# A change to a kernel

A Trainium2 kernel in raw Bass. Each change is traced through the code before it is run; then its result is given, and at the end why.

## The inputs

From the reference program:

~~~python
D_MODEL = 1024
BATCH = 1
SEQ = 512
DEPTH = 1
D_MIX = D_MODEL
CONV_CH = D_MIX // 2
CONV_WIDTH = 31
FOX_HEADS = 8
FOX_HEAD_DIM = 64
FOX_WIDTH = FOX_HEADS * FOX_HEAD_DIM
Q_BLOCK = 128
N_MEM = 256
MEM_HEADS = 4
MEM_HEAD_DIM = 128
MEM_INNER = MEM_HEADS * MEM_HEAD_DIM
D_FF = 4 * D_MODEL
EPS = 1e-6
NEG_INF = -1e30
IN_COLS = 2 * CONV_CH + 3 * FOX_WIDTH + FOX_HEADS
DEPTH_2 = 2
N_MIXERS = 2
N_MLA_LAYERS = (DEPTH_2 + 1) // N_MIXERS
N_HYENA_LAYERS = DEPTH_2 // N_MIXERS
MLA_HEADS = 8
QK_NOPE_DIM = 128
QK_ROPE_DIM = 64
V_HEAD_DIM = 128
Q_LORA_RANK = 384
KV_LORA_RANK = 256
MLA_IN_DIM = Q_LORA_RANK + KV_LORA_RANK + QK_ROPE_DIM
ROPE_THETA = 10000.0
HYENA_ORDER = 2
HYENA_EMB_DIM = 33
HYENA_FILTER_WIDTH = 64
HYENA_FAST_DECAY = 0.3
HYENA_SLOW_DECAY = 1.5
HYENA_TARGET = 1e-2
SHORT_CONV_WIDTH = 3
D_FF_2 = 2816
FFN_CONV_WIDTH = 3
NORM_EPS = 1e-5
RMS_EPS = 1e-6
DEEPNORM_ALPHA = (2.0 * DEPTH_2) ** 0.25
DEEPNORM_BETA = (8.0 * DEPTH_2) ** -0.25
def setup_inputs(seed=0):
    out = dict(first_inputs(seed))
    for name, value in second_inputs(seed + 1).items():
        if name != "x":
            out[name + "_2"] = value
    return out
def setup_inputs(seed=0):
    import zlib
    import numpy as np
    out = dict(_drawn_inputs(seed))
    spreads = {}
    factors = {'mla_g_q_2': 8.0,
     'mla_g_kv_2': 8.0,
     'hy_freq_2': 4.566,
     'hy_d_bias_2': 4.884,
     'ln1_b_2': 2.675}
    for name, (base, spread) in spreads.items():
        noise = np.random.default_rng([zlib.crc32(name.encode()), seed]).standard_normal(out[name].shape)
        drawn = base * np.exp(spread * noise) if base else spread * noise
        out[name] = __import__('jax').numpy.asarray(drawn.astype(out[name].dtype))
    for name, factor in factors.items():
        out[name] = (out[name] * factor).astype(out[name].dtype)
    return out
~~~

## The kernel

This version passes the check below. Parts that the changes do not touch are left out, as marked.

~~~python
from contextlib import ExitStack
import numpy as np
import concourse.bass as bass
from concourse import mybir
F = mybir.dt.float32
R = mybir.dt.float32r
I32 = mybir.dt.int32
ALU = mybir.AluOpType
ACT = mybir.ActivationFunctionType
AX = mybir.AxisListType.X
S = 512
D = 1024
ALPHA = float(np.float32((2.0 * 2) ** 0.25))
MAGIC = 12582912.0
TWO_PI = 6.283185307179586
C1 = 6.28125
C2 = 0.0019350051879882812
C3 = TWO_PI - C1 - C2
TURN = 6.283185
# ... lines 20 to 26 stand in the diff
PCOLS = [("g_mix_pre", 8), ("g_mix_post", 8), ("g_mem_pre", 8), ("g_mem_post", 8), ("g_memkv", 8),
         ("g_mlp_pre", 8), ("g_mlp_post", 8), ("conv_w", 124), ("conv_b", 4), ("cln_g", 4), ("cln_b", 4),
# ... lines 29 to 35 stand in the diff
    _at += _w
NPC = _at
CHUNKS = [
    ("dft_cs", 0, 2048), ("dft_kx", 0, 256), *[("win_ag", i, 2048) for i in range(4)], *[("win_v", i, 2048) for i in range(2)],
    *[("win_qk", i, 2048) for i in range(4)], *[("w_mk", i, 2048) for i in range(2)],
# ... lines 41 to 68 left out
    def then_inc(self, sem, n):
        return self
QUIET = Quiet()
class Values:
# ... lines 73 to 76 left out
    def up(self, sem, *names, by=1):
        n = self.count[id(sem)] = self.count.get(id(sem), 0) + by
        for name in names:
            self.value[name] = (sem, n)
        return sem, by
    def now(self, sem):
        return sem, self.count.get(id(sem), 0)
    def at(self, *name):
        if not self.final:
            return None, 0
        return self.value[name]
class Lane:
    def __init__(self, eng):
        self.eng, self.passed = eng, {}
    def wait_ge(self, sem, value):
        if self.eng is None or self.passed.get(id(sem), 0) >= value:
            return
        self.eng.wait_ge(sem, value)
        self.passed[id(sem)] = value
    def mm(self, out, lhs, rhs, start, stop, shared=False):
        if self.eng is None:
            return QUIET
        if shared:
            return self.eng.matmul(out, lhs, rhs, start=start, stop=stop, skip_group_check=True)
        return self.eng.matmul(out, lhs, rhs, start=start, stop=stop)
    def mm3(self, out, lh, ll, rh, rl, start, stop, shared=False):
        self.mm(out, ll, rh, start, False, shared)
        self.mm(out, lh, rl, False, False, shared)
        return self.mm(out, lh, rh, False, stop, shared)
    def turn(self, out, src, ident):
        return QUIET if self.eng is None else self.eng.transpose(out, src, ident)
    def act(self, out, src, fn, scale=1.0, bias=0.0, total=None):
        if self.eng is None:
            return QUIET
        if total is not None:
            return self.eng.activation(out, src, fn, bias=bias, scale=scale, accum_out=total)
        if fn == ACT.Copy:
            return self.eng.activation(out, src, fn, scale=scale)
        return self.eng.activation(out, src, fn, scale=scale, bias=bias)
    def copy(self, out, src, scale=1.0):
        return self.act(out, src, ACT.Copy, scale)
    def tt(self, out, a, b, op):
        return QUIET if self.eng is None else self.eng.tensor_tensor(out, a, b, op)
    def ts(self, out, a, s1, s2, o1, o2=None):
        if self.eng is None:
            return QUIET
        if s2 is None:
            return self.eng.tensor_scalar(out, a, s1, None, o1)
        return self.eng.tensor_scalar(out, a, s1, s2, o1, o2)
    def stt(self, out, a, s, b, o1, o2):
        if self.eng is None:
            return QUIET
        return self.eng.scalar_tensor_tensor(out=out, in0=a, scalar=s, in1=b, op0=o1, op1=o2)
    def low(self, out, src, high):
# ... lines 131 to 138 stand in the diff
        return QUIET if self.eng is None else self.eng.tensor_copy(out, src)
    def dma(self, dst, src):
        return QUIET if self.eng is None else self.eng.dma_start(dst, src)
class Ring:
    def __init__(self, n):
        self.n, self.order, self.slot, self.before = n, [], {}, {}
    def add(self, *name):
        k = len(self.order)
        self.slot[name] = k % self.n
        self.before[name] = self.order[k - self.n] if k >= self.n else None
# ... lines 149 to 193 left out
def build(nc, t):
# ... lines 195 to 200 left out
    with es:
        psum = [es.enter_context(nc.psum_tensor(f"ps{i}", [128, 512], F)) for i in range(8)]
        acc, act_tile, dve_tile, pool_tile = sem("acc"), sem("act_tile"), sem("dve_tile"), sem("pool_tile")
# ... lines 204 to 209 left out
        for name in ("par", "idt", "mk", "zf", "f1", "fw", "dec", "wf", "e0", "e000", "e001", "e010", "e011",
                     "tri", "mem", "pos", "swap", "xs", "xl0", "xl1",
                     *[f"x{k}" for k in range(8)], *[f"aug{q}{g}" for q in range(4) for g in range(2)],
                     *[f"out{k}" for k in range(8)]):
            land[name] = sem("c_" + name)
        V = Values()
        up, at, now = V.up, V.at, V.now
        ring = temporaries()
        bank_of, earlier = {}, {}
        X = sb("X", 0, [128, 8, 512])
# ... lines 220 to 229 left out
        SM = sb("SM", 77, [128, 256])
# ... lines 231 to 250 left out
        QH = sb("QH", A + 32, [128, 4, 512], R)
        QL = sb("QL", A + 40, [128, 4, 512], R)
        KH = sb("KH", A + 48, [128, 4, 512], R)
        KL = sb("KL", A + 56, [128, 4, 512], R)
# ... lines 255 to 260 left out
        QA = sb("QA", A + 109, [128, 2, 512], R)
        KA = sb("KA", A + 113, [128, 2, 512], R)
# ... lines 263 to 313 left out
        PA = sb("PA", A + 88, [128, 4, 512])
# ... lines 315 to 331 left out
        def par(name, i=0, p=slice(0, 128)):
            c = POFF[name] + i
            return PAR[p, c:c + 1]
        def place(n):
            return W3[n] if n in THIRD else (WH[n % 2], WL[n % 2])
        def bank(*group):
            return psum[bank_of[group]]
        def sums_of(nb, *group):
            return bank(*group)[:, 0:SUMW * nb:SUMW]
        def tmp(*name):
            return TMP[ring.slot[name]]
        def blk(i):
            return slice(128 * i, 128 * i + 128)
# ... lines 345 to 360 left out
        def logits(h, i):
            c = 128 if i == 1 else 0
            return bank("fs", h, max(i, 1))[:, c:c + 128 * (i + 1)]
        def turned(j):
            return slice((0, 512, 896)[j], (512, 896, 1280)[j])
        def tensor_program(pe):
# ... lines 367 to 394 left out
            def column_sum(parts, nb=4, first=0):
                for group, ap, need, freed, done in parts:
                    ps = bank(*group) if group in begun else open_bank(*group, hold=True)
                    pe.wait_ge(*at(*need))
                    for b in range(nb):
                        ins = pe.mm(ps[:, SUMW * b:SUMW * b + SUMW], ap[:, blk(first + b)], ONE[:, 0:SUMW],
                                    group not in begun and b == 0,
                                    done is not None, shared=True)
# ... lines 403 to 423 left out
            def total(*group, ap, need, hold=False):
                ps = open_bank(*group, hold=hold)
                pe.wait_ge(*at(*need))
                pe.mm(ps[:], ONE[:], ap, True, True).then_inc(*up(acc, group))
            def gemm(group, chunks, KT, MT, operand, need, after=None, between=None, base=0, head=True, within=None,
                     halves=None, tail=None):
                def step(ps, m, k, wh, wl, h=None, *sub):
                    col = (k * MT + m) * 128
                    pe.wait_ge(*at(*need(k), *sub))
# ... lines 433 to 491 left out
            for l in range(3):
                for c in range(2):
# ... lines 494 to 502 left out
                    pe.mm(ps[0:64, 0:256], lhs, rhs, True, True).then_inc(*up(acc, ("mlp", l, c)))
            def make_h(sgn, o, c, rb):
                for q in (rb, 2 + rb):
# ... lines 506 to 509 left out
                    pe.mm3(ps[:], H3H[:, blk(q)], H3L[:, blk(q)], WPH[:, w:w + 512], WPL[:, w:w + 512],
                           True, True).then_inc(*up(acc, ("h", sgn, o, q, c)))
            def spectrum(n, o, kind, part, nm, between=None):
                wh, wl = chunk(n)
                for c in range(2):
                    for m in range(nm):
                        ps = open_bank("sp", o, kind, m, c)
                        for kt in range(2):
# ... lines 518 to 520 left out
                            ins = pe.mm3(ps[:], wh[:, col:col + 128], wl[:, col:col + 128], HPH[:, part, q, half(c)],
# ... lines 522 to 540 left out
            for k in range(8):
                pe.wait_ge(*at("hn", 0, k))
                ins = pe.mm3(ps[0:8, :], FH[:, 8 * k:8 * k + 8], FL[:, 8 * k:8 * k + 8], *feat(k), k == 0, k == 7)
            ins.then_inc(*up(acc, ("f",)))
            column_sum([(("xcol",), DG, ("xacc", 7), None, ("xcol",))])
            spread("rs", 0, slot=4)
            def turn_f(n):
                if n == 0:
                    ps = open_bank("ft_")
                    pe.wait_ge(*at("fs_"))
                    for b in range(4):
                        ins = pe.turn(ps[:, 8 * b:8 * b + 8], FZ[:, blk(b)], IDT[0:8, 0:8])
# ... lines 553 to 563 left out
            for k in range(4):
                ins = pe.mm(ps[0:8, 128 * k:512], SM[:, 128 + 8 * k:136 + 8 * k], DG[:, 0:512 - 128 * k], k == 0, k == 3)
# ... lines 566 to 568 left out
            for c, n in enumerate(CH["win_v"]):
                wh, wl = chunk(n)
                for b in range(4):
                    for k in range(4):
                        kk = 4 * c + k
                        ins = pe.mm3(vb[b][:], HH[:, kk, blk(b)], HL[:, kk, blk(b)], wh[:, 512 * k:512 * k + 512],
# ... lines 575 to 579 left out
            def qk_tile(n):
# ... lines 581 to 584 left out
                for k in range(8):
                    col = (2 * k + n % 2) * 128
                    ins = pe.mm3(ps[:], wh[:, col:col + 128], wl[:, col:col + 128], *feat(k), k == 0, k == 7)
                ins.then_inc(*up(acc, ("qk", n), *[("w_used", CH["win_qk"][n // 2])] * (n % 2)))
            def fox_s(h):
                pb, j, ab, g = 64 * (h % 2), h // 2, 32 * (h % 4), h // 4
                hd = slice(pb, pb + 64)
                for i in (0, 2, 3):
                    open_bank("fs", h, max(i, 1))
# ... lines 594 to 610 stand in the diff
                for j in range(4):
                    if j < 3:
                        ps = open_bank("ft", h, j)
                    for i in range(j, 4):
                        pe.wait_ge(*at("pn", h, i))
                        c = 256 if j == 3 else 128 * (i - j)
# ... lines 617 to 619 left out
            def fox_pv(h):
                ps = open_bank("fo", h)
                for j in range(4):
# ... lines 623 to 625 left out
                    ins = pe.mm3(ps[:, 128 * j:512], VH[:, j, blk(h // 2)], VL[:, j, blk(h // 2)], PTH[:, q], PTL[:, q],
                                 j == 0, j == 3, shared=True)
                ins.then_inc(*up(acc, ("fo", h)))
            def mem_k(c):
                n = CH["w_mk"][c]
                wh, wl = chunk(n)
                for m in range(2):
                    ps = open_bank("mk", 2 * c + m)
                    for k in range(8):
                        col = (2 * k + m) * 128
                        pe.wait_ge(*at("hm", k))
                        ins = pe.mm3(ps[:, 0:256], wh[:, col:col + 128], wl[:, col:col + 128], HMH[k], HML[:, k, :],
# ... lines 638 to 644 left out
            for h in range(8):
# ... lines 646 to 648 left out
                if h == 6:
                    column_sum([(("cq2",), CO2[:, 0, :], ("c2acc", 3), None, ("cq2",))])
                    spread("mr", slot=28, nb=2)
# ... lines 652 to 655 left out
                if h == 5:
                    total("cmu", ap=DG[:], need=("cacc", 3))
                    close("co", 0)
                    close("co", 1)
                    column_sum([(("ms",), MSQ[:, 0, :], ("msum", 1), None, ("ms",))], nb=2)
                if h == 6:
                    spread("crs", slot=20)
            mem_k(1)
            def cat_tile(k):
                return feat(k) if k < 4 else (QH[:, k - 4, :], QL[:, k - 4, :])
            def post(s, name):
# ... lines 667 to 672 left out
                spread("rps", s, slot=12)
# ... lines 674 to 676 left out
            for c, n in enumerate(CH["w_mv"]):
                wh, wl = chunk(n)
                for b in range(2):
                    for k in range(4):
                        kk = 4 * c + k
                        ins = pe.mm3(vb[b][:], HMH[kk][:, blk(b)], HML[:, kk, blk(b)], wh[:, 512 * k:512 * k + 512],
# ... lines 683 to 687 left out
            def mem_q(n):
# ... lines 689 to 691 left out
                for k in range(8):
                    col = (2 * k + n % 2) * 128
                    pe.wait_ge(*at("hn", 1, k))
                    ins = pe.mm3(ps[:], wh[:, col:col + 128], wl[:, col:col + 128], *feat(k), k == 0, k == 7)
                ins.then_inc(*up(acc, ("mq", n), *[("w_used", w)] * (n % 2)))
            def mem_s(h):
                for i in range(4):
# ... lines 699 to 703 left out
                    ins = pe.mm3(ps[:, c:c + 256], QMH[:, h, blk(i)], QML[:, h, blk(i)], KMH[:, h, :], KML[:, h, :],
# ... lines 705 to 707 left out
            def mem_t(h):
                for j in range(2):
                    ps = open_bank("mt", h, j)
                    for i in range(4):
                        pe.wait_ge(*at("mp", h, i))
                        ins = pe.turn(ps[:, blk(i)], PM[h % 2][:, i, blk(j)], IDT[:])
# ... lines 714 to 780 left out
            def swap(*group, src, need):
                ps = open_bank(*group)
                pe.wait_ge(*at("swap"))
                pe.wait_ge(*at(*need))
                pe.mm(ps[:], SWAP[:], src, True, True).then_inc(*up(acc, group))
# ... lines 786 to 831 left out
            def mla_s(h):
                p, hh = h // 2, h % 2
                for i in range(4):
# ... lines 835 to 841 left out
                    pe.mm(ps[:], QR[hh][:, blk(i)], KRH[:], False, True).then_inc(*up(acc, ("ls", h, i)))
# ... lines 843 to 1008 left out
        def scalar_program(act):
# ... lines 1010 to 1019 left out
            def out(*names):
                return up(act_tile, *names)
            def high(dst, src, name, scale=1.0):
                act.copy(dst, src, scale).then_inc(*out((*name, "hi")))
# ... lines 1024 to 1078 left out
            def x_high(k):
# ... lines 1080 to 1083 left out
                if ring.before["xs", k] is not None:
                    act.wait_ge(*at("tf", *ring.before["xs", k]))
                act.act(tmp("xs", k)[:], X[:, k, :], ACT.Square, ROOT_D).then_inc(*out(("xsq", k)))
            for o in range(2):
# ... lines 1088 to 1099 left out
                for c in range(2):
                    for m in range(4):
                        stage(o, "s", m, c)
                        if o == 1 and 4 * c + m < 6:
                            x_high(4 * c + m + 2)
                        if o == 0 and m in (0, 2):
                            h_high(0, 1, c, m // 2)
# ... lines 1107 to 1115 stand in the diff
            def scale_out(name):
                act.wait_ge(*at("rs", name))
                if name == 0:
                    act.wait_ge(*at("e010"))
# ... lines 1120 to 1122 left out
            root(("xcol",), 0, "eps6")
# ... lines 1124 to 1128 left out
            act.wait_ge(*now(act_tile))
            act.act(e1, e1, ACT.Exp, -1.0).then_inc(*out())
            act.wait_ge(*now(act_tile))
            act.act(e1, e1, ACT.Ln, 1.0, par("one")).then_inc(*out(("ln",)))
# ... lines 1133 to 1141 left out
            act.wait_ge(*now(act_tile))
# ... lines 1143 to 1150 left out
            for b in range(4):
                act.wait_ge(*at("v", b))
                act.wait_ge(*at("inv", "xs"))
                act.act(VH[:, b, :], bank("v", b)[:], ACT.Identity, SM[:, 4 + b:5 + b]).then_inc(*out(("vv", b, "hi")))
            def qk_high(n):
# ... lines 1156 to 1160 left out
                high((KH if n % 2 else QH)[:, n // 2, :], tmp("qk", n)[:], ("k" if n % 2 else "q", n // 2))
            def expo(group, dst, nk, scale, slot, *need):
                h, i = group[1:]
                act.wait_ge(*at("max", *group))
                for name in need:
                    act.wait_ge(*at(*name))
                act.act(dst, bank(*group)[:, 0:nk], ACT.Exp, scale, SM[:, slot + i:slot + i + 1],
                        SM[:, slot + 4 + i:slot + 5 + i]).then_inc(*out(("exp", *group), ("free", *group)))
            def fox_exp(h):
                for i in range(4):
                    s = 32 * (h % 2) + 160 + i
                    act.wait_ge(*at("max", "fs", h, i))
                    if h:
                        act.wait_ge(*at("ft", h - 1, 2))
                    else:
                        for q in range(4):
                            for g in range(2):
                                act.wait_ge(*at("aug", q, g))
                    act.act(PP[:, POFS[i]:POFS[i] + 128 * (i + 1)], logits(h, i), ACT.Exp, 1.0, SM[:, s:s + 1],
                            SM[:, s + 4:s + 5]).then_inc(*out(("exp", "fs", h, i), *[("free", "fs", h, i)] * (i > 0)))
            def fox_norm(h):
                for i in range(4):
                    s, p = 32 * (h % 2) + 168 + i, PP[:, POFS[i]:POFS[i] + 128 * (i + 1)]
                    act.wait_ge(*at("rcp", "fs", h))
                    act.wait_ge(*at("exp", "fs", h, i))
# ... lines 1186 to 1193 left out
            def fox_high(h):
                hd = slice(64 * (h % 2), 64 * (h % 2) + 64)
                act.wait_ge(*at("fo", h))
                high(QH[hd, h // 2, :], bank("fo", h)[hd, :], ("cat", 4 + h // 2) if h % 2 else ("att", h))
# ... lines 1198 to 1209 left out
            for h in range(8):
                fox_turned(h)
                if h == 6:
                    root(("cq2",), 16, "eps6")
# ... lines 1214 to 1219 left out
                if h == 7:
                    for j in range(4):
# ... lines 1222 to 1224 left out
                        act.wait_ge(*now(act_tile))
# ... lines 1226 to 1283 left out
            def mem_exp(h):
                slot = 32 * (h % 2) + 160
                for i in range(4):
# ... lines 1287 to 1289 left out
                    act.act(PM[h % 2][:, i, :], bank("ms_", h, i // 2)[:, 256 * (i % 2):256 * (i % 2) + 256], ACT.Exp,
                            SM[:, 20 + i:21 + i], SM[:, slot + i:slot + i + 1], SM[:, slot + 4 + i:slot + 5 + i]).then_inc(
# ... lines 1292 to 1311 left out
            root(("st", 1), 0, "eps6")
# ... lines 1313 to 1336 left out
            root(("ys", 2), 8, "eps6")
            post(2, Y2, "g_mlp_pre", ("mq", 3))
            def down_high(group, k, *need):
                act.wait_ge(*at(group, "mid", k))
                for x in need:
# ... lines 1342 to 1355 left out
            for c, n in enumerate(CH["w_up"]):
                weights(n + 1)
                if c == 1:
                    root(("st", 2), 0, "eps6")
# ... lines 1360 to 1363 left out
            root(("ys", 3), 8, "eps6")
# ... lines 1365 to 1369 left out
            act.wait_ge(*now(act_tile))
            act.act(CS[:], AN2[:], ACT.Sin, -1.0, par("halfpi")).then_inc(*out(("cosine",)))
# ... lines 1372 to 1375 left out
            for c, n in enumerate(CH["mla_in"]):
                weights(n + 1)
                for m in (2 * c, 2 * c + 1):
# ... lines 1379 to 1384 left out
                        act.wait_ge(*at("tf", *ring.before["cq", i]))
                        act.act(tmp("cq", i)[:], bank("mi", m)[:], ACT.Square, (384.0 if i < 3 else 256.0) ** -0.5).then_inc(
                            *out(("cqsq", i), ("free", "mi", m)))
                    else:
# ... lines 1389 to 1395 stand in the diff
            q_high(2)
            weights(CH["uq"][0])
            root(("cvs",), 16, "eps6")
            act.wait_ge(*at("rkt"))
# ... lines 1400 to 1406 left out
            def nope(p):
                weights(CH["uq"][p] + 1)
                for m in range(2):
                    act.wait_ge(*at("uq", p, m))
                    if p:
                        act.wait_ge(*at("ls", 2 * p - 1, 3))
# ... lines 1413 to 1415 left out
            def rotated(p):
                act.wait_ge(*at("rqt", p))
                for m in range(2):
                    hd = slice(64 * m, 64 * m + 64)
                    high(QR[m][hd, :], tmp("rq", p)[hd, :], ("qr", p, m))
# ... lines 1421 to 1432 left out
                    act.wait_ge(*at("v2", p, b))
                    if p:
                        act.wait_ge(*at("lo", 2 * p - 1))
                    high(V2H[:, 2 * b:2 * b + 2, :], bank("v2", p, b)[:].rearrange("p (a c) -> p a c", a=2), ("vl", p, b))
# ... lines 1437 to 1443 stand in the diff
                    act.act(PA[:, i, :], PA[:, i, :], ACT.Identity, SM[:, s:s + 1]).then_inc(*out(("lp", h, i)))
            def mla_turned(h):
                for j in range(4):
                    act.wait_ge(*at("lt", h, j))
# ... lines 1448 to 1480 left out
            def deep_root(d, c):
                v = SM[:, 24:28] if c is None else SM[:, 24 + 2 * c:26 + 2 * c]
                act.wait_ge(*at("var", d, c))
                act.act(v, v, ACT.Sqrt, 1.0, par("eps5")).then_inc(*out(("sd", d, c)))
# ... lines 1485 to 1609 left out
        def vector_program(dve):
            taps = [0]
            def out(*names):
                return up(dve_tile, *names)
# ... lines 1614 to 1618 left out
            def low(dst, src, hi, name, *names):
                dve.wait_ge(*at(*name, "hi"))
                dve.low(dst, src, hi).then_inc(*out(name, *names))
# ... lines 1622 to 1624 left out
            def inverse(sums, slot, names, nb=4):
                dve.wait_ge(*at("root", *sums))
                dve.recip(SM[:, slot + 4:slot + 4 + nb], SM[:, slot:slot + nb]).then_inc(*out(*names))
            dve.fill(ONE[:], 1.0).then_inc(*out(("ones",)))
            dve.wait_ge(*at("f1"))
            dve.ts(SM[0:64, 196:197], SM[0:64, 195:196], 1.0 / TWO_PI, None, ALU.mult).then_inc(*out())
            def reduce_angle(arg, P, *names):
                kq = TMP[4][0:P, :]
                dve.wait_ge(*now(dve_tile))
                dve.ts(kq, arg, 1.0 / TWO_PI, MAGIC, ALU.mult, ALU.add).then_inc(*out())
                dve.wait_ge(*now(dve_tile))
                dve.ts(kq, kq, MAGIC, None, ALU.subtract).then_inc(*out())
                for c in (C1, C2, C3):
                    dve.wait_ge(*now(dve_tile))
                    dve.stt(arg, kq, -c, arg, ALU.mult, ALU.add).then_inc(*out())
                dve.wait_ge(*now(dve_tile))
                dve.ts(arg, arg, PI_IN, -PI_IN, ALU.min, ALU.max).then_inc(*out(*names))
            def layer(l):
                for c in range(2):
                    p = slice(256 * c, 256 * c + 256)
                    arg, kq = bank("mlp", l, c)[0:64, 0:256], TMP[4][0:64, p]
                    dve.wait_ge(*now(dve_tile))
                    dve.wait_ge(*at("mlp", l, c))
                    dve.ts(arg, arg, SM[0:64, 192 + l:193 + l], SM[0:64, 196:197], ALU.add, ALU.mult).then_inc(*out())
                    dve.wait_ge(*now(dve_tile))
                    dve.ts(kq, arg, MAGIC, None, ALU.add).then_inc(*out())
                    dve.wait_ge(*now(dve_tile))
# ... lines 1652 to 1670 left out
            def h_mirror(n):
# ... lines 1672 to 1674 left out
                dve.tt(b[:], b[:], DEC[:, 2 + rb, half(c)], ALU.mult).then_inc(*out(("hd", n)))
            def h_sum(n):
                sgn, o, c, rb = UNITS[n]
                dve.wait_ge(*at("hd", n))
# ... lines 1679 to 1713 left out
            inverse(("xcol",), 0, [("inv", "xs"), ("col", "rs", 0)])
# ... lines 1715 to 1718 left out
            bf = PAR[:, POFF["b_forget"]:POFF["b_forget"] + 8]
# ... lines 1720 to 1726 left out
            db = POFF["d_bias"]
# ... lines 1728 to 1731 left out
            dve.ts(SM[:, 96:128], SM[:, 32:64], 0.0, None, ALU.min).then_inc(*out())
            dve.wait_ge(*now(dve_tile))
            dve.wait_ge(*at("ln"))
            dve.tt(SM[:, 128:160], SM[:, 96:128], SM[:, 64:96], ALU.subtract).then_inc(*out(("lf",)))
            def convolve(n, upto):
                while n and taps[0] < len(TAPS) and TAPS[taps[0]][0] <= upto:
                    j, w = TAPS[taps[0]]
                    taps[0] += 1
                    n -= 1
                    sums = bank("co", j % 2)[:]
                    if w == 0:
                        dve.wait_ge(*at("u0"))
                        dve.wait_ge(*at("u", j))
                        if j < 2:
                            dve.wait_ge(*at("free", *earlier["co", j]))
                        else:
                            dve.wait_ge(*at("tap", j - 2, 30))
                        dve.ts(sums, U[:, j, 0:512], par("conv_w", 31 * j), par("conv_b", j), ALU.mult,
                               ALU.add).then_inc(*out(("tap", j, 0)))
                    elif w < 30:
                        dve.wait_ge(*at("tap", j, w - 1))
                        dve.stt(sums, U[:, j, w:w + 512], par("conv_w", 31 * j + w), sums, ALU.mult,
                                ALU.add).then_inc(*out(("tap", j, w)))
                    else:
                        dve.wait_ge(*at("tap", j, 29))
                        dve.stt(CO[:, j, :], U[:, j, 30:542], par("conv_w", 31 * j + 30), sums, ALU.mult,
                                ALU.add).then_inc(*out(("tap", j, 30), *[("free", "co", j % 2)] * (j > 1)))
            def gated(j):
# ... lines 1760 to 1764 left out
                convolve(6, j - 1)
# ... lines 1766 to 1769 left out
                convolve(6, j)
# ... lines 1771 to 1775 left out
            for b in range(4):
                convolve(4, 3)
            for b in range(4):
# ... lines 1779 to 1781 left out
                convolve(2, 3)
            def qk_out(n):
# ... lines 1784 to 1787 left out
                vacant("qk", n)
                dve.stt(tmp("qk", n)[:], bank("qk", n)[:], 1.0 if n % 2 else 0.125, RS[:], ALU.mult, ALU.mult).then_inc(
                    *out(("qkt", n), ("free", "qk", n)))
                if n % 2:
# ... lines 1792 to 1799 stand in the diff
                dve.wait_ge(*at(*group))
                dve.rmax(mx, bank(*group)[:, 0:nk]).then_inc(*out())
                dve.wait_ge(*now(dve_tile))
                dve.ts(mx, mx, scale, -1.0, ALU.mult, ALU.mult).then_inc(*out(("max", *group)))
                dve.wait_ge(*at("exp", *group))
                dve.recip(SM[:, slot + 8 + i:slot + 9 + i], SM[:, slot + 4 + i:slot + 5 + i]).then_inc(
                    *out(("rcp", *group)))
            def fox_max(h):
# ... lines 1808 to 1819 stand in the diff
                dve.recip(SM[:, s + 4:s + 8], SM[:, s:s + 4]).then_inc(*out(("rcp", "fs", h)))
            def fox_low(h):
                hd = slice(64 * (h % 2), 64 * (h % 2) + 64)
                low(QL[hd, h // 2, :], bank("fo", h)[hd, :], QH[hd, h // 2, :],
# ... lines 1824 to 1839 left out
            for h in range(8):
# ... lines 1841 to 1843 left out
                if h < 7:
# ... lines 1845 to 1848 left out
                    convolve(3, 3)
# ... lines 1850 to 1852 left out
                convolve(7, 3)
# ... lines 1854 to 1862 left out
                if h == 4:
                    convolve(200, 3)
# ... lines 1865 to 1877 left out
            def post(s, Y, g, g2):
                inverse(("ys", s), 8, [("col", "rps", s)])
                dve.wait_ge(*at("free", *earlier["yp", s]))
                for k in range(10):
# ... lines 1882 to 1893 left out
                    if k == 0:
                        dve.wait_ge(*at("xr", s, 0))
                        if g2 is None:
                            dve.cast(HH[:, 0, :], X[:, 0, :]).then_inc(*out(("hn", s, 0, "hi")))
                        else:
                            dve.ts(HH[:, 0, :], X[:, 0, :], par(g2), None, ALU.mult).then_inc(*out(("hn", s, 0, "hi")))
                    if k == 0 or k > 2:
                        j = max(k - 2, 0)
                        dve.wait_ge(*at("hn", s, j, "hi"))
                        if g2 is None:
# ... lines 1904 to 1907 left out
            def add_squares(s, Y, start=1, end=7):
                for k in range(start, end + 1):
                    dve.wait_ge(*at("hsq", s, k))
                    if k > 1:
                        dve.wait_ge(*now(dve_tile))
# ... lines 1913 to 1930 left out
            def mem_rcp(h):
# ... lines 1932 to 1935 left out
                for i in (2, 3):
                    p = PM[h % 2][:, i, :]
                    dve.ts(p, p, SM[:, s + 8 + i:s + 9 + i], None, ALU.mult).then_inc(*out(("mp", h, i)))
# ... lines 1939 to 1952 left out
            dve.ts(SM[:, 24:28], SM[:, 4:8], -MEM_SCALE, None, ALU.mult).then_inc(*out())
            dve.ts(SM[:, 20:24], SM[:, 4:8], MEM_SCALE, None, ALU.mult).then_inc(*out(("mscale",)))
# ... lines 1955 to 1978 left out
            for n in range(32):
# ... lines 1980 to 1984 left out
                dve.wait_ge(*now(dve_tile))
# ... lines 1986 to 1994 left out
            dve.wait_ge(*now(dve_tile))
            dve.ts(ANG[:], ANG[:], par("inv"), None, ALU.mult).then_inc(*out())
            reduce_angle(ANG[:], 128, ("angle",))
            dve.wait_ge(*at("sine"))
            dve.ts(SN[:], SN[:], par("sgn"), None, ALU.mult).then_inc(*out(("tab",)))
            def normed(name, group, k, src, g, hi, lo, ready, last):
                dve.wait_ge(*at(group))
                vacant(name, k)
                dve.stt(tmp(name, k)[:], src, par(g, k), bank(group)[:], ALU.mult, ALU.mult).then_inc(
# ... lines 2004 to 2014 left out
            inverse(("cqs",), 8, [("col", "nq")])
# ... lines 2016 to 2018 left out
            def rope(plain, copied, swapped, dst, name):
# ... lines 2020 to 2025 left out
                dve.wait_ge(*now(dve_tile))
# ... lines 2027 to 2036 left out
            def turn_q(p):
                vacant("rq", p)
                if p:
                    dve.wait_ge(*at("ls", 2 * p - 1, 3))
                rope(("uq", p, 2), ("qrs", p), ("qx", p), tmp("rq", p)[:], ("rqt", p))
            def rotated(p):
                for m in range(2):
                    hd, other = slice(64 * m, 64 * m + 64), slice(64 - 64 * m, 128 - 64 * m)
                    low(QR[m][other, :], tmp("rq", p)[hd, :], QR[m][hd, :], ("qr", p, m), *[("tf", "rq", p)] * m)
# ... lines 2046 to 2049 left out
                for b in range(2):
                    low(V2L[:, 2 * b:2 * b + 2, :], bank("v2", p, b)[:].rearrange("p (a c) -> p a c", a=2),
                        V2H[:, 2 * b:2 * b + 2, :], ("vl", p, b), ("free", "v2", p, b))
            def mla_max(h):
                slot = 32 * (h % 2) + 160
# ... lines 2055 to 2063 stand in the diff
                dve.recip(SM[:, slot + 4:slot + 8], SM[:, slot:slot + 4]).then_inc(*out(("rcp", "ls", h)))
            def mla_turned(h):
                for j in range(4):
                    low(PAL[:, j, :], bank("lt", h, j)[:], PAH[:, j, :], ("lpt", h, j), ("free", "lt", h, j))
# ... lines 2068 to 2108 left out
            def moments(d, c):
                w, h = (4, 0) if c is None else (2, 2 * c)
                mu, va, sq = [SM[:, i + h:i + h + w] for i in (12, 24, 28)]
                dve.wait_ge(*at("ds", d, c))
                dve.ts(mu, sums_of(w, "ds", d, c), 1.0 / D, None, ALU.mult).then_inc(
                    *out(("col", "mu", d, c), ("free", "ds", d, c)))
                dve.wait_ge(*now(dve_tile))
                dve.tt(sq, mu, mu, ALU.mult).then_inc(*out())
                dve.wait_ge(*now(dve_tile))
                dve.wait_ge(*at("dq", d, c))
                dve.tt(va, sums_of(w, "dq", d, c), sq, ALU.subtract).then_inc(
                    *out(("var", d, c), ("free", "dq", d, c)))
            def deviation(d, c):
                w, h = (4, 0) if c is None else (2, 2 * c)
                dve.wait_ge(*at("sd", d, c))
                dve.recip(SM[:, 20 + h:20 + h + w], SM[:, 24 + h:24 + h + w]).then_inc(*out(("col", "rstd", d, c)))
            def deep_norm(d, group):
# ... lines 2126 to 2151 left out
                for c in range(2):
# ... lines 2153 to 2155 left out
                    for k in range(9):
                        if k < 8:
                            scaled(k, c)
                        if c == 0 and k == 0:
                            dve.wait_ge(*at("xn", d, 0, 0))
                            dve.ts(HH[:, 0, 0:256], X[:, 0, 0:256], par(b), None, ALU.add).then_inc(
# ... lines 2162 to 2174 left out
            def deep_norm_whole(d, split):
# ... lines 2176 to 2187 left out
                for k in range(9):
# ... lines 2189 to 2193 left out
                    if split and k == 0:
                        dve.wait_ge(*at("xn", d, 0))
                        dve.ts(HH[:, 0, :], X[:, 0, :], par(g), par(b), ALU.mult, ALU.add).then_inc(
                            *out(("hn", 4 + d, 0, "hi")))
                        dve.ts(X[:, 0, :], X[:, 0, :], par(g), par(b), ALU.mult, ALU.add).then_inc(*out(("x1", d, 0)))
# ... lines 2199 to 2205 left out
            def ffn(l):
                for n in range(44):
# ... lines 2208 to 2212 left out
                    dve.ts(o, q[:, 0:512], par(cw, 3 * j), None, ALU.mult).then_inc(*out())
                    dve.wait_ge(*now(dve_tile))
                    dve.stt(o, q[:, 1:513], par(cw, 3 * j + 1), o, ALU.mult, ALU.add).then_inc(*out())
                    dve.wait_ge(*now(dve_tile))
# ... lines 2217 to 2236 left out
            for n in range(24):
# ... lines 2238 to 2240 left out
                dve.ts(y[:], q[:, 0:512], par("w_short", 3 * n), None, ALU.mult).then_inc(*out())
                dve.wait_ge(*now(dve_tile))
                dve.stt(y[:], q[:, 1:513], par("w_short", 3 * n + 1), y[:], ALU.mult, ALU.add).then_inc(*out())
                dve.wait_ge(*now(dve_tile))
# ... lines 2245 to 2283 left out
            for o in range(2):
# ... lines 2285 to 2297 left out
                for m in range(8):
# ... lines 2299 to 2308 left out
                    dve.wait_ge(*now(dve_tile))
                    dve.tt(v1, v1, ps[:, 256:512], ALU.add).then_inc(*out())
                    dve.tt(v2, v2, ps[:, 256:512], ALU.subtract).then_inc(*out(("zv", o, m), ("free", "zi", o, m)))
                    if gated_here(o, m):
                        dve.wait_ge(*now(dve_tile))
# ... lines 2314 to 2332 left out
        def pool_program(pool):
# ... lines 2334 to 2347 left out
            def out(*names):
                return up(pool_tile, *names)
# ... lines 2350 to 2382 left out
            def add_up(dst, tile, n, need, name, freed=None, start=1):
                for k in range(start, n + 1):
                    if k > 1:
                        pool.wait_ge(*at(*name, k - 1))
                    pool.wait_ge(*at(*need, 0))
                    pool.wait_ge(*at(*need, k))
# ... lines 2389 to 2401 left out
            pool.fill(QA[:].bitcast(F), 1.0).then_inc(*out(("qa",)))
            pool.fill(KA[:].bitcast(F), 1.0).then_inc(*out(("ka",)))
# ... lines 2404 to 2481 left out
            def z_turn(o, j, *need):
                a, b, tm = VG[0][:, j, 0:256], VG[0][:, j, 256:512], turning(o, j)
                pool.wait_ge(*at(*need))
# ... lines 2485 to 2535 left out
        def sync_program(sp):
            def load(name, dst, src):
                sp.dma(dst, src).then_inc(*up(land[name], (name,), by=16))
# ... lines 2539 to 2595 left out
            for q, (dst, src, row) in enumerate([(QA, CHI, 0), (QA, CLO, 1), (KA, NHI, 2), (KA, NLO, 3)]):
                for g in range(2):
                    sp.dma(dst[row:row + 97:32, g, :].bitcast(F), src[4 * g:4 * g + 4, :].bitcast(F)).then_inc(
# ... lines 2599 to 2603 left out
            sp.wait_ge(*at("fs", 7, 3))
# ... lines 2605 to 2685 left out
def layout(v):
# ... lines 2687 to 2725 left out
        up = v["ffn_w_up_2"][l]
# ... lines 2727 to 2758 left out
    fs = np.zeros((64, 256), f32)
    fs[0:33, 0:64] = v["hy_fw1_2"][0]
    fs[:, 64:128] = v["hy_fw2_2"][0]
    fs[:, 128:192] = v["hy_fw3_2"][0]
    for i, n in enumerate(("hy_fb1_2", "hy_fb2_2", "hy_fb3_2", "hy_freq_2")):
        fs[:, 192 + i] = v[n][0]
    o["fsmall"] = fs
# ... lines 2766 to 2774 left out
    def put(name, x):
        c = x.reshape(-1, 128).T
        p[:, POFF[name]:POFF[name] + c.shape[1]] = c
# ... lines 2778 to 2787 left out
            put(f"{n}{l}", v[f"{n}_2"][l])
    p[:, POFF["b_forget"]:POFF["b_forget"] + 8] = v["b_forget"]
    inv = (1.0 / (np.float32(10000.0) ** (np.arange(0, 64, 2, dtype=f32) / np.float32(64)))).astype(f32)
    p[:, POFF["inv"]] = np.tile(inv, 4)
# ... lines 2792 to 2797 stand in the diff
    return o
def kernel(**inputs):
    import concourse.bacc as _bacc
    from concourse.bass_utils import run_bass_kernel_spmd as _run
# ... lines 2802 to 2814 left out
~~~

## The check

Each version is built for the chip and then run in the instruction-level simulator with its race detector on. The run must end, and the outputs must be finite and agree with the reference within bounds. A version can fail by a data race, a semaphore race, a deadlock, NaN or inf, wrong values, a read of memory that it has not written, or a refusal by the build. The simulator fills memory that was never written with NaN and refuses most reads of bytes that still belong to an earlier tile.

## Change 1, to the kernel above

~~~diff
--- before.py
+++ after.py
@@ -20,7 +20,7 @@
 PI_IN = 3.1415925
 HALF_PI = 1.5707963267948966
 MEM_SCALE = float(128.0 ** -0.5)
-MLA_SCALE = float(192.0 ** -0.5)
+MLA_DIM = 192.0
 ROOT_D = 1.0 / 32
 _EVEN, _ODD = ([(j + c, w) for j in (0, 2) for w in range(31)] for c in range(2))
 TAPS = _EVEN[:12] + [t for pair in zip(_EVEN[12:], _ODD) for t in pair] + _ODD[50:]
@@ -29,7 +29,8 @@
          ("g_q", 3), ("g_kv", 2), ("w_short", 72), ("d_bias", 16), ("ffn_conv0", 132), ("ffn_conv1", 132),
          ("ln1_g0", 8), ("ln1_b0", 8), ("ln2_g0", 8), ("ln2_b0", 8),
          ("ln1_g1", 8), ("ln1_b1", 8), ("ln2_g1", 8), ("ln2_b1", 8), ("b_forget", 8),
-         ("inv", 1), ("sgn", 1), ("one", 1), ("eps6", 1), ("eps5", 1), ("halfpi", 1)]
+         ("inv", 1), ("sgn", 1), ("one", 1), ("eps6", 1), ("eps5", 1), ("halfpi", 1),
+         ("eps6q", 1)]
 POFF, _at = {}, 0
 for _n, _w in PCOLS:
     POFF[_n] = _at
@@ -131,8 +132,12 @@
         return self.tt(out, src, high.bitcast(F), ALU.subtract)
     def recip(self, out, src):
         return QUIET if self.eng is None else self.eng.reciprocal(out, src)
-    def rmax(self, out, src):
-        return QUIET if self.eng is None else self.eng.reduce_max(out, src, AX)
+    def rmax(self, out, src, negate=False):
+        if self.eng is None:
+            return QUIET
+        if negate:
+            return self.eng.reduce_max(out, src, AX, negate=True)
+        return self.eng.reduce_max(out, src, AX)
     def fill(self, out, v):
         return QUIET if self.eng is None else self.eng.memset(out, v)
     def cast(self, out, src):
@@ -594,17 +599,16 @@
                 for i in range(4):
                     nk = 128 * (i + 1)
                     pe.mm(logits(h, i)[:, nk - 128:nk], IDR[:], MKR[:], i != 1, False, True)
+                for q in range(4):
+                    pe.wait_ge(*at("aug", q, g))
+                for i in range(4):
+                    pe.mm(logits(h, i), QA[ab:ab + 4, g, blk(i)], KA[ab:ab + 4, g, 0:128 * (i + 1)], False, False, True)
                 pe.wait_ge(*at("q", j))
                 pe.wait_ge(*at("k", j))
                 for i in range(4):
                     nk = 128 * (i + 1)
-                    pe.mm3(logits(h, i), QH[hd, j, blk(i)], QL[hd, j, blk(i)], KH[hd, j, 0:nk], KL[hd, j, 0:nk],
-                           False, False, True)
-                for q in range(4):
-                    pe.wait_ge(*at("aug", q, g))
-                for i in range(4):
-                    ins = pe.mm(logits(h, i), QA[ab:ab + 4, g, blk(i)], KA[ab:ab + 4, g, 0:128 * (i + 1)], False, True,
-                                True)
+                    ins = pe.mm3(logits(h, i), QH[hd, j, blk(i)], QL[hd, j, blk(i)], KH[hd, j, 0:nk], KL[hd, j, 0:nk],
+                                 False, True, True)
                     if i:
                         ins.then_inc(*up(acc, ("fs", h, i)))
             def fox_t(h):
@@ -1107,9 +1111,9 @@
                         if m == 1 and o == 0 and c == 1:
                             wp_high(1, 1, 0)
                             wp_high(1, 1, 1)
-            def root(sums, slot, eps, nb=4):
+            def root(sums, slot, eps, nb=4, scale=1.0):
                 act.wait_ge(*at(*sums))
-                act.act(SM[:, slot:slot + nb], sums_of(nb, *sums), ACT.Sqrt, 1.0, par(eps)).then_inc(
+                act.act(SM[:, slot:slot + nb], sums_of(nb, *sums), ACT.Sqrt, scale, par(eps)).then_inc(
                     *out(("root", *sums), ("free", *sums)))
             def roots_next():
                 act.act(SM[:, 255:256], par("one"), ACT.Sqrt)
@@ -1389,7 +1393,7 @@
                         act.wait_ge(*at("angle"))
                         act.copy(KRS[:], bank("mi", 0)[:]).then_inc(*out(("krs",)))
                     if m == 3:
-                        root(("cqs",), 8, "eps6")
+                        root(("cqs",), 8, "eps6q", scale=MLA_DIM)
                     if m == 4:
                         q_high(0)
                         q_high(1)
@@ -1437,7 +1441,7 @@
             def mla_exp(h):
                 for i in range(4):
                     need = [("lt", h - 1, 3)] if h else [("kr",), ("krs",)]
-                    expo(("ls", h, i), PA[:, i, :], 512, MLA_SCALE, 32 * (h % 2) + 160, *need)
+                    expo(("ls", h, i), PA[:, i, :], 512, 1.0, 32 * (h % 2) + 160, *need)
                 for i in range(4):
                     s = 32 * (h % 2) + 168 + i
                     act.wait_ge(*at("rcp", "ls", h))
@@ -1792,8 +1796,8 @@
                     low(KL[:, j, :], tmp("qk", n)[:], KH[:, j, :], ("k", j), ("tf", "qk", n))
                 else:
                     low(QL[:, j, :], tmp("qk", n)[:], QH[:, j, :], ("q", j), ("tf", "qk", n))
-                if n < 3:
-                    convolve((7, 6, 3)[n], 3)
+                if n < 2:
+                    convolve((8, 8)[n], 3)
             def maximum(group, nk, scale, slot):
                 i = group[2]
                 mx = SM[:, slot + i:slot + i + 1]
@@ -1808,12 +1812,8 @@
                 s = 32 * (h % 2) + 160
                 for i in range(4):
                     dve.wait_ge(*at("fs", h, max(i, 1)))
-                    dve.rmax(SM[:, s + i:s + i + 1], logits(h, i)).then_inc(*out())
-                    if i:
-                        mx = SM[:, s + (0 if i == 1 else i):s + i + 1]
-                        dve.wait_ge(*now(dve_tile))
-                        dve.ts(mx, mx, -1.0, None, ALU.mult).then_inc(
-                            *out(("max", "fs", h, i), *[("max", "fs", h, 0)] * (i == 1)))
+                    dve.rmax(SM[:, s + i:s + i + 1], logits(h, i), True).then_inc(
+                        *out(*[("max", "fs", h, i)] * (i > 0), *[("max", "fs", h, 0)] * (i == 1)))
             def fox_rcp(h):
                 s = 32 * (h % 2) + 164
                 dve.wait_ge(*at("exp", "fs", h, 3))
@@ -2055,9 +2055,7 @@
                 for i in range(4):
                     mx = SM[:, slot + i:slot + i + 1]
                     dve.wait_ge(*at("ls", h, i))
-                    dve.rmax(mx, bank("ls", h, i)[:]).then_inc(*out())
-                    dve.wait_ge(*now(dve_tile))
-                    dve.ts(mx, mx, MLA_SCALE, -1.0, ALU.mult, ALU.mult).then_inc(*out(("max", "ls", h, i)))
+                    dve.rmax(mx, bank("ls", h, i)[:], True).then_inc(*out(("max", "ls", h, i)))
             def mla_rcp(h):
                 slot = 32 * (h % 2) + 164
                 dve.wait_ge(*at("exp", "ls", h, 3))
@@ -2792,6 +2790,7 @@
     p[:, POFF["sgn"]] = np.where(np.arange(128) % 64 < 32, -1.0, 1.0)
     p[:, POFF["one"]] = 1.0
     p[:, POFF["eps6"]] = 1e-6
+    p[:, POFF["eps6q"]] = 192e-6
     p[:, POFF["eps5"]] = 1e-5
     p[:, POFF["halfpi"]] = HALF_PI
     o["par"] = p
~~~

### Trace

1. Hunks in order.
 - Constants: `MLA_SCALE` becomes `MLA_DIM = 192.0`.
 - `PCOLS`: one column, `eps6q`, appended.
 - `rmax`: optional `negate`.
 - `fox_s`: the QA/KA products move before the Q/K products; banks ("fs", h, 1..3), semaphore `acc`.
 - `root`: a `scale` argument; the "cqs" call passes 192 and `eps6q`, writing SM columns 8..11.
 - `mla_exp`: scale 1.0.
 - `qk_out`: `convolve` counts 7, 6, 3 become 8, 8.
 - `fox_max` and `mla_max`: the separate negation and its self-wait go; SM columns 160.. and 192.. are touched.
 - `layout`: fills `eps6q` with 192e-6.

2. Parameter width. The columns sum as 56 (seven gains), 124 + 12 = 192 in total, 5 for g_q and g_kv (197), 72 (269), 16 (285), 264 (549), 64 (613), 8 (621), 6 (627), and the new one makes 628. Each row is now 2512 bytes, up from 2508. The line that places PAR is left out. Visible buffers sit at whole KiB offsets, and 2508 and 2512 bytes both round up to the same KiB. `POFF` and `NPC` come from the loop, so the appended name moves no earlier offset. The host writes column 627 beside the other constants, and it arrives with `par`.

3. Accumulation in `fox_s`. Does the new first writer clear or add wrongly? For i=0 the mask matmul has start True on columns 0:128 of the bank ("fs", h, 1), which clears that bank's bits. For i=1 start is False, and its mask lands at columns 256:384, where the bits are clear, so it overwrites. The Trainium skill's PSUM page states that a matmul without the first flag overwrites where the bit is clear and adds where it is set. The QA/KA product for i=0 then adds on 0:128. For i=1 it overwrites 128:256 and adds on 256:384. For i=2 it overwrites 0:256 and adds on 256:384; for i=3 it overwrites 0:384 and adds on 384:512. All Q/K products follow with start False and add. No start is issued after data is in place, so each column still receives all its terms.

4. Signals in `fox_s`. `mm3` returns its third matmul, and `ins.then_inc` for i=1,2,3 hangs on that one. The increment named ("fs", h, 1) comes after the i=0 and i=1 products, and the skill says matmuls complete in program order. The last QA/KA products come before it too, so a reader of `logits(h, i)` sees the finished sum. `stop` is True only on the final product of each region, and all of these matmuls pass `shared`.

5. Could PE deadlock by waiting for "aug" earlier? The old order already waited for the same four increments before any "fs" increment. Between the old and new positions there were only the q/k waits and Q/K products without increments. Nothing can have depended on them, so the set of conditions before the first "fs" signal is unchanged. QA/KA for g are read only after all four q waits.

6. `rmax` in `fox_max`. h=0 gives s=160. Trip i=0 writes SM 160 with `out()` unnamed; i=1 writes 161 and names both ("max","fs",0,1) and ("max","fs",0,0); i=2 writes 162; i=3 writes 163. The old i=1 negation covered columns 160:162, so both needed negating; now each reduction negates its own. The exponential of i=0 waits for the value of the i=1 increment, hence after both. For h=7, s=192 and the names follow likewise. Is any value negated twice or not at all? Every i in 0..3 passes True, and the `ts` is gone.

7. Removed self-waits. They protected the read of mx by the negation, which no longer exists. Do later DVE instructions lean on them? `fox_rcp` waits for ("exp","fs",h,3), an ACT instruction behind the last maximum, and `mla_rcp` is the same with "ls". Convolution taps wait by their own names ("tap", j, w-1). `Lane.passed` skips a wait only when one at least as large was really issued, so dropping these makes later waits emit rather than vanish. Reuse of SM 160..163 at h=2 follows the h=0 exponentials, which DVE waited for before its h=0 reciprocal.

8. Operand of the negated reduction: fp32 PSUM in, one SBUF column out, along the free axis, which is legal for VectorE. The Trainium skill does not say how the negate option behaves; the code uses it as a negated result, exactly what the bias of the exponential needs.

9. MLA scale. Old: exp(x/√192 − max/√192). New root: sqrt(192·mean + 192e-6) = √192·sqrt(mean + 1e-6). `inverse(("cqs",), 8, ...)` then yields the reciprocal with a factor 1/√192. `normed` multiplies the q latent by it; the up projection and rotation are linear, so the nope and rope parts both carry it once. KV uses ("cvs",), whose root call keeps scale 1 and `eps6`, so K and V are unscaled. `mla_exp` and `mla_max` then both use scale 1. The factor enters once, epsilon included.

10. Is scale or sign consistent elsewhere? `maximum` keeps its own multiply. Other `root` calls default to 1.0. No printed line still names `MLA_SCALE`.

11. Convolution schedule. Taps before `qk_out`: gated gives 6, 12+6=18, 30, 42; the b loops add 16 and 8, making 66. Old totals: 73, 79, 82; new: 74, 82, 82. Tap (1,30) is at list index 12+2·30+1=73, the 74th tap, so it moves from n=1 to n=0. It needs tap (1,29), already issued. Tap (3,0) is the 76th, in n=1 both ways, and waits for (1,30). The U tiles were finished in `gated`, ahead on the same program. The write of CO row 1 comes slightly sooner; CO's placement line is left out, but row 0 is already written before qk (its tap is the 49th). No wait on a later qk result enters.

12. Weighing. The riskiest new access is the exponential of ("fs", h, 0) reading the bias that an unnamed reduction wrote; it is closed by `*[("max", "fs", h, 0)] * (i == 1)` on the following DVE reduction. The PSUM reorder closes on bit state, and the scale fold closes algebraically. No fault is found in the printed lines; the forecast is that the version passes, with slight doubt over hidden placements.

Verdict before the run: it passes the check (chance of passing: 91 in 100).

### Result

The version passed the check. It also gave the right result on a Trainium2 chip.

## Why change 1 passed

A near version failed with a data race:

~~~text
PsumBankConflict: PSUM bank conflict (core 0): DVE READ(ps7) and the earlier PE WRITE(ps7) both use PSUM bank 7, partitions 0-31, and nothing orders them: the earlier instruction is PE instruction #733 and engine DVE is only synchronized with PE instructions through #730.
Prior Instruction I-7884 :  PE Matmult out=[dt.float32@ps7_set+128:[[512, 128], [1, 256]]] in=[dt.float32r@KH_111_set:[[2048, 64], [1, 256]], dt.float32r@QH_109_set+128:[[2048, 64], [1, 128]]] start_tensor_calc=False stop_tensor_calc=True tile_size=(64, 128) tile_position=(0, 0)  update:S[acc]++1
[cut]
~~~

From that version to this one:

~~~diff
--- before.py
+++ after.py
@@ -608,6 +608,8 @@
                 for i in range(4):
                     nk = 128 * (i + 1)
-                    pe.mm3(logits(h, i), QH[hd, j, blk(i)], QL[hd, j, blk(i)], KH[hd, j, 0:nk], KL[hd, j, 0:nk],
-                           False, True, True).then_inc(*up(acc, ("fs", h, i)))
+                    ins = pe.mm3(logits(h, i), QH[hd, j, blk(i)], QL[hd, j, blk(i)], KH[hd, j, 0:nk], KL[hd, j, 0:nk],
+                                 False, True, True)
+                    if i:
+                        ins.then_inc(*up(acc, ("fs", h, i)))
             def fox_t(h):
                 for j in range(4):
@@ -1810,6 +1812,7 @@
                 s = 32 * (h % 2) + 160
                 for i in range(4):
-                    dve.wait_ge(*at("fs", h, i))
-                    dve.rmax(SM[:, s + i:s + i + 1], logits(h, i), True).then_inc(*out(("max", "fs", h, i)))
+                    dve.wait_ge(*at("fs", h, max(i, 1)))
+                    dve.rmax(SM[:, s + i:s + i + 1], logits(h, i), True).then_inc(
+                        *out(*[("max", "fs", h, i)] * (i > 0), *[("max", "fs", h, 0)] * (i == 1)))
             def fox_rcp(h):
                 s = 32 * (h % 2) + 164
~~~

The weak point is the bank shared by rows 0 and 1 of a head. `logits` puts both in `bank("fs", h, max(i, 1))`: row 0 in columns 0:128, row 1 in 128:384. Disjoint columns do not help: the PSUM page's rule is one bank and quadrant, whatever the address.

Three guards hold. PE signals only under `if i:`, after row 1's last product. DVE waits on `("fs", h, max(i, 1))` before reducing row 0. `("max", "fs", h, 0)` is tied to row 1's reduction, so ACT's exponential of row 0 starts after both DVE reads.

The near version signalled row 0 by itself, and DVE waited on `("fs", h, i)`. Its message shows a PE write at ps7+128, 256 columns wide, with QH at +128: row 1's high-by-high product. DVE was synchronized only through #730. Three products make one `mm3`, so #730 fits row 0's last and #733 row 1's last. The DVE read is likely row 0's `rmax`; its text is cut. That version also lost the third guard, so an ACT read of row 0 against DVE's read of row 1 is a likely second conflict, not run.

The scale fold is consistent too: √192 enters once, with 192e-6 as its epsilon.

The trace in hindsight. The forecast was right. Step 4 decided it: the row 1 signal "comes after the i=0 and i=1 products". Step 6 closed the ACT side through the max names.



There is a gap: the shared bank was never tested as a bank conflict, and DVE's `max(i, 1)` wait was not quoted. Step 12 ranked the SM bias as riskiest, while the near run broke on the bank.

Steps 2 and 11 rested partly on left-out placements of PAR and CO. Step 9 took the linear path through left-out lines, and step 8 guessed the negate behaviour. The pass in the simulator and the right result on the chip settle these for this version.

To carry over. When a per-row signal or a merged maximum is split up, check which rows share a PSUM bank: a row's reader must be ordered against every write by another engine to that bank and quadrant, even in other columns (it waits for the write, or the later write waits for it), and reads by two engines must be ordered too.
